# A change to a kernel

A Trainium2 kernel in Tile for eight cores. Each change is traced through the code before it is run; then its result is given, and at the end why.

## The inputs

From the reference program:

~~~python
D_MODEL = 1024
BATCH = 1
SEQ = 128
DEPTH = 2
DEC_BATCH = 1
DEC_SEQ = 256
PAST_LEN = 128
GRID_W = 64
N_MIXERS = 2
N_HYENA_LAYERS = (DEPTH + 1) // 2
N_ATTN_LAYERS = DEPTH // 2
SHORT_CONV = 3
FILTER_HIDDEN = 64
N_BANDS = 16
POS_EMB_DIM = 1 + 2 * N_BANDS
DECAY_TARGET = 1e-2
FAST_DECAY_PCT = 0.3
SLOW_DECAY_PCT = 1.5
N_HEADS = 16
HEAD_DIM = D_MODEL // N_HEADS
WIN_ROWS = 8
WIN_COLS = 16
Q_BLOCK = 128
N_GROUPS = 4
EXPERTS_PER_GROUP = 4
N_EXPERTS = N_GROUPS * EXPERTS_PER_GROUP
TOP_K = 2
D_EXPERT = 512
DEEPNORM_ALPHA = (2 * DEPTH) ** 0.25
DEEPNORM_BETA = (8 * DEPTH) ** -0.25
LN_EPS = 1e-5
kernel_name = 'hybrid_hyena_natten_hmoe_diffusion_step'
~~~

The reference program's inputs, by name, type and shape, before any split over the cores:

~~~text
x_prompt: bfloat16 [1, 128, 1024]
x_sample: bfloat16 [1, 256, 1024]
cache_k: bfloat16 [1, 1, 16, 128, 64]
cache_v: bfloat16 [1, 1, 16, 128, 64]
c: bfloat16 [1, 1024]
c_ctx: bfloat16 [1024]
w_ada: bfloat16 [2, 1024, 6144]
b_ada: bfloat16 [2, 6144]
ln_g: bfloat16 [2, 2, 1024]
ln_b: bfloat16 [2, 2, 1024]
hy_w_in: bfloat16 [1, 1024, 3072]
hy_b_in: bfloat16 [1, 3072]
hy_conv_w: bfloat16 [1, 3, 3072]
hy_conv_b: bfloat16 [1, 3072]
hy_f_w1: bfloat16 [1, 33, 64]
hy_f_b1: bfloat16 [1, 64]
hy_f_w2: bfloat16 [1, 64, 64]
hy_f_b2: bfloat16 [1, 64]
hy_f_w3: bfloat16 [1, 64, 2048]
hy_f_freq: bfloat16 [1, 64]
hy_decay: bfloat16 [1, 2048]
hy_d: bfloat16 [1, 1024]
hy_w_out: bfloat16 [1, 1024, 1024]
hy_b_out: bfloat16 [1, 1024]
na_w_qkv: bfloat16 [1, 1024, 3072]
na_b_qkv: bfloat16 [1, 3072]
na_rpb: bfloat16 [1, 16, 15, 31]
na_w_out: bfloat16 [1, 1024, 1024]
na_b_out: bfloat16 [1, 1024]
moe_w_group: bfloat16 [2, 1024, 4]
moe_b_group: bfloat16 [2, 4]
moe_w_expert: bfloat16 [2, 1024, 16]
moe_b_expert: bfloat16 [2, 16]
moe_w_up: bfloat16 [2, 16, 1024, 1024]
moe_w_down: bfloat16 [2, 16, 512, 1024]
~~~

## The kernel

This version passes the check below. Parts that the changes do not touch are left out, as marked.

~~~python
import math
import numpy as np
import ml_dtypes
import concourse.bass as bass
from concourse import mybir
BF = mybir.dt.bfloat16
F32 = mybir.dt.float32
I32 = mybir.dt.int32
ALU = mybir.AluOpType
ACTF = mybir.ActivationFunctionType
AX = mybir.AxisListType
E8 = ("core_a", "core_b", "hbm")
G8 = [list(range(8))]
ALPHA = math.sqrt(2.0)
EPS = 1e-5
TWO_PI = 2.0 * math.pi
MAGIC = 12582912.0
NEG = -1.0e30
def input_shard_spec():
    return {
        "moe_w_up": (None, E8, None, None),
        "moe_w_down": (None, E8, None, None),
    }
def _bf(a):
    return np.ascontiguousarray(a.astype(ml_dtypes.bfloat16))
def _dft(L):
    t = np.arange(L)[:, None]
    k = np.arange(L)[None, :]
    ang = 2.0 * math.pi * (k + 0.5) * t / (2 * L)
    return np.cos(ang), np.sin(ang)
def _consts():
    cS, sS = _dft(256)
    cP, sP = _dft(128)
# ... lines 34 to 43 left out
    ident = np.eye(128)
# ... lines 45 to 48 left out
    def feat(L):
        pos = np.arange(L, dtype=np.float64)[:, None]
        t = pos / (L - 1)
        bands = np.linspace(1e-4, 15, 16)
        ang = (2.0 * math.pi / L) * pos * bands
        return np.concatenate([t, np.cos(ang), -np.sin(ang)], -1), t
# ... lines 55 to 64 left out
def kernel(tc, ins, outs):
    nc = tc.nc
    ins = {k: v[:] for k, v in ins.items()}
    V, A, P, T, S = nc.vector, nc.scalar, nc.gpsimd, nc.tensor, nc.sync
    consts = [nc.inline_tensor(a, name=f"k{i}") for i, a in enumerate(_consts())]
    dft_d, id_d, mask_d, feat_d, cs_d = consts
    NOSYNC = mybir.DependencyInfo(mybir.DependencyClass.NoSync, mybir.DependencyReason.DATA)
    SYNC = mybir.DependencyInfo(mybir.DependencyClass.Sync, mybir.DependencyReason.DATA)
# ... lines 73 to 80 left out
    ):
        pid = S.partition_id()
        pidA = A.partition_id()
        pidP = P.partition_id()
        def own(n):
            return bass.ds(pid * n, n)
        def ownA(n):
            return bass.ds(pidA * n, n)
        def ownP(n):
            return bass.ds(pidP * n, n)
        def exchange(out, in_, stream=None, **kw):
            with tc.collective(replica_groups=G8, shared_outs=[out], sems=1, stream=stream) as cc:
                (r,) = cc.sems
                inc = cc.remote_dma_broadcast_einops(out, in_, remote_sem=r, **kw)
                cc.wait_inc(r, inc, acquire=[out])
        def ps(shape, dt=F32, pool=None, nm="ps"):
            pool = pool or PC
            return pool.tile(shape, dt, name=nm, tag="x")
        ident_t = W.tile([128, 128], BF, name="ident")
        ident = ident_t[:]
        prA = B.tile([18, 128], BF, name="prA")
        prF = B.tile([4, 128], BF, name="prF")
        V.memset(prF[:], 0.0)
        R_ADA = 16
        wadaA = [W.tile([128, 8, 256], BF, name=f"wadaA{l}", tag="wadaA") for l in range(2)]
        wadaB = [W.tile([128, 8, 512], BF, name=f"wadaB{l}", tag="wadaB") for l in range(2)]
        wsrc = [ins["w_ada"][l].rearrange("(t p) n -> p t n", p=128) for l in range(2)]
        featT = B.tile([33, 384], F32, name="featT", tag="mr")
        fw1 = B.tile([33, 64], BF, name="fw1")
        fw2 = B.tile([64, 64], BF, name="fw2")
        fw3 = B.tile([64, 2, 128], BF, name="fw3")
        csm = B.tile([128, 4], F32, name="csm")
        drow = B.tile([1, 128], BF, name="drow")
        decb = B.tile([128, 2, 128], BF, name="decb")
        x3 = B.tile([128, 3, 1024], BF, name="x3", tag="yrS")
        prZ = B.tile([15, 128], BF, name="prZ")
        prB = B.tile([128, 128], BF, name="prB")
        rp = B.tile([14, 128], BF, name="rp")
        ones = B.tile([128, 128], BF, name="ones")
        onesm = B.tile([128, 128], BF, name="onesm")
        S.dma_start(out=prA[0:8], in_=ins["c"][0].rearrange("(t p) -> t p", p=128))
        A.dma_start(out=ident_t[:], in_=id_d[:])
        S.dma_start(out=prA[8:16], in_=ins["c_ctx"].rearrange("(t p) -> t p", p=128))
        A.dma_start(out=prA[16:18], in_=ins["b_ada"][0][ownA(256)].rearrange("(j p) -> j p", p=128))
        for h in range(2):
            S.dma_start(out=wadaA[0][:, 4 * h : 4 * h + 4], in_=wsrc[0][:, 4 * h : 4 * h + 4, own(256)])
        A.preload_act_table_set("silu_and_others")
        S.dma_start(out=featT[:], in_=feat_d[:])
        A.dma_start(out=prF[0:1, 0:64], in_=ins["hy_f_b1"])
        S.dma_start(out=fw1[:], in_=ins["hy_f_w1"][0])
        A.dma_start(out=prF[1:2, 0:64], in_=ins["hy_f_b2"])
        A.dma_start(out=prF[2:3, 0:64], in_=ins["hy_f_freq"])
        A.dma_start(
            out=decb[:],
            in_=ins["hy_decay"][0].rearrange("(a n) -> a n", a=2)[:, ownA(128)][None].to_broadcast([128, 2, 128]),
        )
        V.memset(prB[:], 0.0)
        V.memset(rp[:], 0.0)
        V.memset(ones[:], 1.0)
        V.memset(onesm[:], 1.0 / 1024)
        chain = []
        def load(out, in_, depth=3):
            i = S.dma_start(out=out, in_=in_)
            if len(chain) >= depth:
                tc.add_manual_dep(i.ins, chain[-depth].ins.name, SYNC, reason="pace")
            chain.append(i)
            return i
        def small(out, in_):
            return S.dma_start(out=out, in_=in_)
        def big(out, in_, parts, depth=3):
            n = out.shape[1] // parts
            for i in range(parts):
                load(out[:, n * i : n * i + n], in_[:, n * i : n * i + n], depth=depth)
        R_BIN, R_CW, R_CB = 0, 3, 12
        P.dma_start(out=prZ[0:3], in_=ins["hy_b_in"][0].rearrange("(a n) -> a n", a=3)[:, ownP(128)])
        P.dma_start(out=prZ[3:12], in_=ins["hy_conv_w"][0].rearrange("j (a n) -> (j a) n", a=3)[:, ownP(128)])
        P.dma_start(out=prZ[12:15], in_=ins["hy_conv_b"][0].rearrange("(a n) -> a n", a=3)[:, ownP(128)])
        P.dma_start(out=fw2[:], in_=ins["hy_f_w2"][0])
        P.dma_start(out=csm[:], in_=cs_d[:])
        P.dma_start(out=fw3[:], in_=ins["hy_f_w3"][0].rearrange("k (a n) -> k a n", a=2)[:, :, ownP(128)])
        P.dma_start(out=drow[:], in_=ins["hy_d"][:, ownP(128)])
        R_LNG, R_LNB, R_HBO, R_NBO, R_QKV, R_AB0, R_AB1 = 0, 32, 64, 72, 80, 83, 87
        P.dma_start(out=prB[0:32], in_=ins["ln_g"].rearrange("l s (t p) -> (l s t) p", p=128))
        P.dma_start(out=prB[32:64], in_=ins["ln_b"].rearrange("l s (t p) -> (l s t) p", p=128))
        P.dma_start(out=prB[64:72], in_=ins["hy_b_out"][0].rearrange("(t p) -> t p", p=128))
        P.dma_start(out=prB[72:80], in_=ins["na_b_out"][0].rearrange("(t p) -> t p", p=128))
        P.dma_start(out=prB[80:83], in_=ins["na_b_qkv"][0].rearrange("(a n) -> a n", a=3)[:, ownP(128)])
        P.dma_start(out=prB[83:87], in_=ins["b_ada"][0, 2048:6144][ownP(512)].rearrange("(j p) -> j p", p=128))
        P.dma_start(out=prB[87:89], in_=ins["b_ada"][1, 0:2048][ownP(256)].rearrange("(j p) -> j p", p=128))
        P.dma_start(out=prB[89:93], in_=ins["b_ada"][1, 2048:6144][ownP(512)].rearrange("(j p) -> j p", p=128))
        win = W.tile([128, 8, 3, 128], BF, name="win", tag="win")
        def load_win(a):
            load(
                win[:, :, a],
                ins["hy_w_in"][0].rearrange("(t p) (a n) -> p t a n", p=128, a=3)[:, :, a, own(128)],
            )
        load(x3[:, 2], ins["x_prompt"][0])
        load_win(2)
        load(x3[:, 0:2], ins["x_sample"][0].rearrange("(t p) d -> p t d", p=128))
        load_win(1)
        load_win(0)
        big(wadaB[0], wsrc[0][:, :, 2048:6144][:, :, own(512)], 2)
        dft = W.tile([128, 2560], BF, name="dft", tag="dft")
        load(dft[:], dft_d[:])
        F_S = dft[:, 0:1024].rearrange("p (i t k) -> p i t k", i=2, t=2)
        I_S = dft[:, 1024:2048].rearrange("p (i t k) -> p i t k", i=2, t=2)
        F_P = dft[:, 2048:2304].rearrange("p (i k) -> p i k", i=2)
        I_P = dft[:, 2304:2560].rearrange("p (i k) -> p i k", i=2)
        xo = [B.tile([32, 1024], BF, name="xoS", tag="yfS"), B.tile([16, 1024], BF, name="xoP", tag="yfP")]
        small(xo[0][:], ins["x_sample"][0][own(32)])
        small(xo[1][:], ins["x_prompt"][0][own(16)])
        for h in range(2):
            small(
# ... lines 194 to 196 left out
        wr = [B.tile([128, 8, 20], BF, name=f"wr{l}") for l in range(2)]
        br = [B.tile([1, 20], BF, name=f"br{l}") for l in range(2)]
        def load_router(l):
            small(wr[l][:, :, 0:4], ins["moe_w_group"][l].rearrange("(t p) n -> p t n", p=128))
            small(wr[l][:, :, 4:20], ins["moe_w_expert"][l].rearrange("(t p) n -> p t n", p=128))
            small(br[l][:, 0:4], ins["moe_b_group"][l : l + 1])
            small(br[l][:, 4:20], ins["moe_b_expert"][l : l + 1])
        wout = [W.tile([128, 8, 1024], BF, name=f"wout{l}", tag="wout") for l in range(2)]
        big(wout[0], ins["hy_w_out"][0].rearrange("(t p) n -> p t n", p=128), 4)
        load_router(0)
        wup = [W.tile([128, 2, 8, 1024], BF, name=f"wup{l}", tag=f"wup{l}") for l in range(2)]
        wdn = [W.tile([128, 2, 4, 1024], BF, name=f"wdn{l}", tag="wdn") for l in range(2)]
        def load_up(l, e):
            big(wup[l][:, e], ins["moe_w_up"][l, e].rearrange("(t p) n -> p t n", p=128), 8)
        def load_dn(l):
            for e in range(2):
                big(wdn[l][:, e], ins["moe_w_down"][l, e].rearrange("(t p) n -> p t n", p=128), 4)
        load_up(0, 0)
        rpd = nc.dram_tensor("rpd", [14, 64 * 127], BF)
        load(rpd[:].rearrange("a (c n) -> a c n", n=127), rp[:, None, 0:127].to_broadcast([14, 64, 127]))
        load_up(0, 1)
        load_dn(0)
        big(wadaA[1], wsrc[1][:, :, own(256)], 2)
        big(wadaB[1], wsrc[1][:, :, 2048:6144][:, :, own(512)], 4)
        wqkv = W.tile([128, 8, 3, 128], BF, name="wqkv", tag="win")
        for a in (1, 0, 2):
            load(
                wqkv[:, :, a],
                ins["na_w_qkv"][0].rearrange("(t p) (a n) -> p t a n", p=128, a=3)[:, :, a, own(128)],
            )
        kc = B.tile([128, 2, 64], BF, name="kc")
        small(kc[:], ins["cache_k"][0, 0][own(2)].rearrange("h t d -> t h d"))
        vc = B.tile([128, 2, 64], BF, name="vc")
        small(vc[:], ins["cache_v"][0, 0][own(2)].rearrange("h t d -> t h d"))
        maskt = B.tile([128, 256], BF, name="maskt")
        small(maskt[:], mask_d[:])
        load_router(1)
        bias = B.tile([128, 2, 2, 256], BF, name="bias")
# ... lines 235 to 244 left out
        ST = []
        class Stream:
            pass
        for i, (nm, n, x_t) in enumerate((("S", 32, (0, 1)), ("P", 16, (2,)))):
# ... lines 249 to 252 left out
        sS, sP = ST
        order = (sP, sS)
        mods = [B.tile([128, 2, 6, 8], F32, name=f"mods{l}") for l in range(2)]
        scond = B.tile([128, 2, 8], BF, name="scond")
        pa_ = B.tile([128, 18], F32, name="pa_")
        pfc = B.tile([64, 4], F32, name="pfc")
        pzc = B.tile([128, 15], F32, name="pzc")
        pcb = B.tile([128, 96], F32, name="pcb")
        sc0 = B.tile([128, 2, 8], F32, name="sc0")
        dg = B.tile([128, 9, 128], BF, name="dg")
        zp = {}
        for s in order:
            for a in range(3):
                z = B.tile([128, s.N + 2], BF, name=f"zp{s.nm}{a}", tag=f"qk{s.nm}{a}")
# ... lines 267 to 269 left out
        def ada(l, parts):
            J = sum((2, 4)[q] for q in parts)
            pm = ps([128, J, 2], nm="pm")
            j0 = 0
            for q in parts:
                w = (wadaA, wadaB)[q][l]
                for j in range((2, 4)[q]):
                    for k in range(8):
                        T.matmul(pm[:, j0 + j], w[:, k, 128 * j : 128 * j + 128], scond[:, :, k], start=(k == 0), stop=(k == 7))
                j0 += (2, 4)[q]
            mm = B.tile([128, 2, J], F32, name=f"mm{l}{J}")
            b = pcb[:, R_AB1 : R_AB1 + 6] if l else (pcb[:, R_AB0 : R_AB0 + 4] if parts[0] else pa_[:, R_ADA : R_ADA + 2])
            V.tensor_tensor(mm[:], pm[:].rearrange("p j c -> p c j"), b[:, None, :].to_broadcast([128, 2, J]), ALU.add)
            mt = B.tile([128, 8, 2, J], F32, name=f"mt{l}{J}")
            exchange(mt[:].rearrange("p r c j -> p r (c j)"), mm[:].rearrange("p c j -> p (c j)"), repeat="R p f -> S p R f", stream="m")
            def spread(eng):
                j0 = 0
                for q in parts:
                    n_ = (2, 4)[q]
                    eng.tensor_copy(
                        mods[l][:, :, 2 * q : 2 * q + n_].rearrange("p c a b -> p c (a b)").rearrange("p c (r j) -> p c r j", j=n_),
                        mt[:, :, :, j0 : j0 + n_].rearrange("p r c j -> p c r j"),
                    )
                    j0 += n_
            return spread
        def lncol(base, l, s_):
            o = base + (l * 2 + s_) * 8
            return pcb[:, o : o + 8]
        def c2(col):
            return col[:, None, :].to_broadcast([128, 2, 8])
        def ln_mod(name, gcol, bcol, scale, shift):
            g2 = B.tile([128, 2, 8], BF, name=f"g2{name}")
            b2 = B.tile([128, 2, 8], BF, name=f"b2{name}")
            t = B.tile([128, 2, 8], F32, name=f"t2{name}")
            u_ = B.tile([128, 2, 8], F32, name=f"u2{name}")
            P.tensor_scalar_add(t[:], scale, 1.0)
            P.tensor_tensor(g2[:], t[:], c2(gcol), ALU.mult)
            P.tensor_tensor(u_[:], t[:], c2(bcol), ALU.mult)
            P.tensor_tensor(b2[:], u_[:], shift, ALU.add)
            return g2, b2
        def alpha_cols(name, l, s_):
            a = B.tile([128, 2, 8], F32, name=f"al{name}")
            P.tensor_scalar_mul(a[:, 0], lncol(R_LNG, l, s_), ALPHA)
            P.tensor_scalar_mul(a[:, 1], lncol(R_LNB, l, s_), ALPHA)
            return a[:, 0], a[:, 1]
        def mod(l, c):
            return mods[l][:, :, c]
        def bc(col, n):
            return col[:, :, None].to_broadcast([128, 8, n])
        hs = B.tile([128, 3, 128], BF, name="hs")
        hd = B.tile([128, 3, 128], BF, name="hd")
        K1 = B.tile([128, 3, 2, 128], BF, name="K1")
        K2 = B.tile([128, 3, 2, 128], BF, name="K2")
        h1 = B.tile([64, 384], F32, name="h1")
        h2 = B.tile([64, 384], BF, name="h2")
        dec = {}
        def x_transposed(s):
            s.px = []
            for half in range(2):
                px = ps([128, 4, s.N], BF, nm="px", pool=PM if s is sP else (PFS, PFP)[half])
                for k in range(4):
                    for t, tt in enumerate(s.xt):
                        c = 128 * (4 * half + k)
                        T.transpose(px[:, k, 128 * t : 128 * t + 128], x3[:, tt, c : c + 128], ident)
                s.px.append(px)
        fsc = B.tile([64, 1], F32, name="fsc")
        def sin_layer(pre, brow_, out, i):
            arg = B.tile([64, 384], F32, name=f"arg{i}", tag="yrP")
            V.tensor_scalar(arg[:], pre, pfc[:, brow_ : brow_ + 1], fsc[:], ALU.add, ALU.mult)
            m = B.tile([64, 384], F32, name=f"mr{i}", tag="mr")
            V.tensor_scalar(m[:], arg[:], MAGIC, None, ALU.add)
            V.scalar_tensor_tensor(arg[:], m[:], -MAGIC, arg[:], ALU.add, ALU.subtract)
            A.activation(out=out, in_=arg[:], func=ACTF.Sin, scale=-6.283185)
        def filter_taps(t):
            p3 = ps([128, 256], nm="p3")
            T.matmul(p3[:], h2[:, 128 * t : 128 * t + 128], fw3[:].rearrange("k a n -> k (a n)"), start=True, stop=True)
            hh = Q.tile([128, 256], F32, name="hh")
            V.tensor_tensor(hh[:], p3[:], dec[t][:], ALU.mult)
            if t != 1:
                V.tensor_tensor(hh[0:1, 0:128], hh[0:1, 0:128], drow[:], ALU.add)
            V.tensor_tensor(hs[:, t], hh[:, 0:128], hh[:, 128:256], ALU.add)
            V.tensor_tensor(hd[:, t], hh[:, 128:256], hh[:, 0:128], ALU.subtract)
        def filter_spectrum(f):
            pk = ps([128, 2, 128], nm="pk")
            for i, src in enumerate((hs, hd)):
                if f < 2:
                    for t in range(2):
                        T.matmul(pk[:, i], F_S[:, i, t, 128 * f : 128 * f + 128], src[:, t], start=(t == 0), stop=(t == 1))
                else:
                    T.matmul(pk[:, i], F_P[:, i], src[:, 2], start=True, stop=True)
            sc = 1.0 / 256 if f < 2 else 1.0 / 128
            A.mul(out=K1[:, f], in_=pk[:], mul=sc)
            A.mul(out=K2[:, f, 0], in_=pk[:, 1], mul=-sc)
            A.mul(out=K2[:, f, 1], in_=pk[:, 0], mul=sc)
        cf, ag = [None, None], [None, None]
        cq, lc = [None, None], []
        aq = [None, None]
        bgq_t = B.tile([128, 2, 8], F32, name="bgq")
        bgq = bgq_t[:]
        kcT = B.tile([128, 128], BF, name="kcT")
        def prologue():
            ppA = ps([128, 18], BF, nm="ppA")
            T.transpose(ppA[:], prA[:], ident[0:18, 0:18])
            V.tensor_copy(pa_[:], ppA[:])
            sct = B.tile([128, 16], F32, name="sct")
            A.activation(out=sct[:], in_=pa_[:, 0:16], func=ACTF.Tanh, scale=0.5)
            V.tensor_scalar(sct[:], sct[:], 0.5, 0.5, ALU.mult, ALU.add)
            V.tensor_tensor(scond[:].rearrange("p c t -> p (c t)"), sct[:], pa_[:, 0:16], ALU.mult)
            spreadA = ada(0, (0,))
            ppF = ps([64, 4], BF, nm="ppF")
            T.transpose(ppF[:], prF[:, 0:64], ident[0:4, 0:4])
            ppZ = ps([128, 16], BF, nm="ppZ")
            T.transpose(ppZ[:, 0:15], prZ[:], ident[0:15, 0:15])
            fw1f = B.tile([33, 64], F32, name="fw1f")
            V.tensor_copy(fw1f[:], fw1[:])
            p1 = ps([64, 384], nm="p1")
            T.matmul(p1[:], fw1f[:], featT[:], start=True, stop=True)
            V.tensor_copy(pfc[:], ppF[:])
            V.tensor_scalar_mul(fsc[:], pfc[:, 2:3], 1.0 / TWO_PI)
            V.tensor_copy(pzc[:], ppZ[:, 0:15])
            for a in (2, 1, 0):
                for j in range(3):
                    i = 3 * j + a
                    P.tensor_scalar_mul(dg[:, i], ident, pzc[:, R_CW + i : R_CW + i + 1])
            sin_layer(p1[:], 0, h1[:], 0)
            fw2f = B.tile([64, 64], F32, name="fw2f")
            V.tensor_copy(fw2f[:], fw2[:])
            p2 = ps([64, 384], nm="p2")
            T.matmul(p2[:], fw2f[:], h1[:], start=True, stop=True)
            x_transposed(sP)
            x_transposed(sS)
            spreadA(V)
            V.tensor_scalar_add(sc0[:], mod(0, 1), 1.0)
            modulate_x(sP)
            sin_layer(p2[:], 1, h2[:], 1)
            modulate_x(sS)
            dabs = B.tile([128, 256], F32, name="dabs")
            dfl = decb[:].rearrange("p a n -> p (a n)")
            V.scalar_tensor_tensor(dabs[:], dfl, -1.0, dfl, ALU.mult, ALU.max)
            A.preload_act_table_set("exp_and_others")
            for t in (2, 0, 1):
                d = B.tile([128, 256], F32, name=f"dec{t}", tag="vbS" if t == 0 else f"dec{t}")
                A.activation(out=d[:], in_=dabs[:], func=ACTF.Exp, scale=csm[:, t : t + 1])
                if t != 1:
                    P.tensor_scalar_mul(d[:, 128:256], d[:, 128:256], csm[:, 3:4])
                dec[t] = d
        def prologue2():
            ppB = ps([128, 128], BF, nm="ppB")
            T.transpose(ppB[:], prB[:], ident)
            V.tensor_copy(pcb[:], ppB[:, 0:96])
            ada(0, (1,))(P)
            cf[0] = ln_mod("f0", lncol(R_LNG, 0, 0), lncol(R_LNB, 0, 0), mod(0, 4), mod(0, 3))
            ag[0] = alpha_cols("f0", 0, 0)
            ag[1] = alpha_cols("f1", 1, 0)
            aq[:] = alpha_cols("q", 0, 1)
        def modulate_x(s):
            s.xm = B.tile([128, 8, s.N], BF, name=f"xm{s.nm}", tag=f"hid{s.nm}")
            for k in range(4):
                sc, sh = sc0[:, s.i, k : k + 1], mods[0][:, s.i, 0, k : k + 1]
                V.tensor_scalar(s.xm[:, k], s.px[0][:, k], sc, sh, ALU.mult, ALU.add)
                sc, sh = sc0[:, s.i, 4 + k : 5 + k], mods[0][:, s.i, 0, 4 + k : 5 + k]
                A.activation(out=s.xm[:, 4 + k], in_=s.px[1][:, k], func=ACTF.Identity, scale=sc, bias=sh)
        def first_residual(s):
            n = s.n
            xoT = B.tile([128, 8, n], F32, name=f"xoT{s.nm}", tag="dec1" if s is sS else "dec2")
            pxo = ps([128, 8, n], BF, nm="pxo")
            for k in range(8):
                T.transpose(pxo[:, k], xo[s.i][:, 128 * k : 128 * k + 128], ident[0:n, 0:n])
            A.mul(out=xoT[:], in_=pxo[:], mul=ALPHA)
            gb = B.tile([128, 8], F32, name=f"gb{s.nm}")
            P.tensor_tensor(gb[:], mods[0][:, s.i, 2], pcb[:, R_HBO : R_HBO + 8], ALU.mult)
            s.Rr = B.tile([128, 8, n], BF, name=f"Rr0{s.nm}", tag=f"Rr{s.nm}")
            P.tensor_tensor(s.Rr[:], xoT[:], bc(gb[:], n), ALU.add)
        def hyena(s):
            N, i = s.N, s.i
            nt = N // 128
            fs = (0, 1) if s is sS else (2,)
            def zmm(a):
                pz = ps([128, N], pool=PM, nm="pz")
                for k in range(8):
                    T.matmul(pz[:], win[:, k, a], s.xm[:, k], start=(k == 0), stop=(k == 7))
                bcol = pzc[:, R_BIN + a : R_BIN + a + 1]
                if s is sP:
                    V.tensor_scalar(zp[s.nm, a][:, 1 : N + 1], pz[:], bcol, None, ALU.add)
                else:
                    A.activation(out=zp[s.nm, a][:, 1 : N + 1], in_=pz[:], func=ACTF.Identity, bias=bcol)
            def conv(a):
                pcv = ps([128, N], pool=PM, nm="pcv")
                for j in range(3):
                    T.matmul(pcv[:], dg[:, 3 * j + a], zp[s.nm, a][:, j : j + N], start=(j == 0), stop=(j == 2))
                return pcv, pzc[:, R_CB + a : R_CB + a + 1]
            zmm(2)
            if s is sP:
                filter_taps(2)
            yield (1.7 if s is sS else 1.4), 0.0, False
            zmm(1)
            pcv, cb = conv(2)
            vs = B.tile([128, N], F32, name=f"vs{s.nm}", tag=f"cb{s.nm}")
            A.activation(out=vs[:], in_=pcv[:], func=ACTF.Identity, bias=cb)
            if s is sP:
                filter_spectrum(2)
                filter_taps(0)
                filter_taps(1)
            yield (1.4 if s is sS else 0.8), 0.0, False
            zmm(0)
            pcv, cb = conv(1)
            u = B.tile([128, N], BF, name=f"u{s.nm}")
            V.scalar_tensor_tensor(u[:], pcv[:], cb, vs[:], ALU.add, ALU.mult)
            if s is sP:
                filter_spectrum(0)
                filter_spectrum(1)
                prologue2()
            yield (1.4 if s is sS else 1.4), 0.4, False
            pu = ps([128, nt, 128], BF, nm="pu")
            for t in range(nt):
                T.transpose(pu[:, t], u[:, 128 * t : 128 * t + 128], ident)
            ut = B.tile([128, nt, 128], BF, name=f"ut{s.nm}")
            V.tensor_copy(ut[:], pu[:])
            pcv, cb = conv(0)
            x0s = B.tile([128, N], F32, name=f"x0{s.nm}", tag=f"cd{s.nm}")
            A.activation(out=x0s[:], in_=pcv[:], func=ACTF.Identity, bias=cb)
            yield 0.5, 0.2, False
            AB = B.tile([128, len(fs), 2, 2, 128], BF, name=f"AB{s.nm}")
            for fi, f in enumerate(fs):
                pU = ps([128, 2, 128], nm="pU")
                for i_ in range(2):
                    for t in range(nt):
                        Fm = F_S[:, i_, t, 128 * f : 128 * f + 128] if s is sS else F_P[:, i_]
                        T.matmul(pU[:, i_], Fm, ut[:, t], start=(t == 0), stop=(t == nt - 1))
                V.tensor_tensor(AB[:, fi, 0], pU[:], K1[:, f], ALU.mult)
                V.tensor_tensor(AB[:, fi, 1], pU[:], K2[:, f], ALU.mult)
            yield 0.4, 0.7, False
            py = ps([128, N], pool=s.pf, nm="py")
            cnt, tot = 0, 4 * len(fs)
            for fi in range(len(fs)):
                for i_ in range(2):
                    for h in range(2):
                        Im = I_S[:, i_, fi] if s is sS else I_P[:, i_]
                        T.matmul(py[:], AB[:, fi, i_, h], Im, start=(cnt == 0), stop=(cnt == tot - 1))
                        cnt += 1
            yx = B.tile([128, 8, s.n], BF, name=f"yx{s.nm}")
            V.tensor_tensor(yx[:].rearrange("p r i -> p (r i)"), py[:], x0s[:], ALU.mult)
            s.mix_in = yx
            yield (1.0 if s is sS else 0.4), 0.3, False
        def layer_norm(s, po, gcol, Rr, g, b, pe):
            n = s.n
            big_ = s is sS
            bn = lambda ap: ap[:, None, :].to_broadcast([128, 8, n])
            def t(shape, dt, nm):
                return B.tile(shape, dt, name=nm, tag=f"{nm}{s.nm}")
# ... lines 520 to 530 left out
            y, w, rstd = t([128, n], F32, "y0"), t([128, n], F32, "w0"), t([128, n], BF, "rstd")
            A.copy(out=mean[:], in_=pst[:, 0:n])
            A.activation(out=msq[:], in_=pst[:, 0:n], func=ACTF.Square)
            V.tensor_tensor(v1[:], vb[:, :, 0:n], bn(mean), ALU.subtract)
            V.scalar_tensor_tensor(var[:], pst[:, n : 2 * n], EPS, msq[:], ALU.add, ALU.subtract)
# ... lines 536 to 549 left out
        def residual(s, g, b):
            n = s.n
            P.tensor_tensor(s.nn[:], s.v1[:], s.bn(s.rstd), ALU.mult)
            Rr = B.tile([128, 8, n], BF, name="Rr", tag=f"Rr{s.nm}")
            tmp = B.tile([128, 8, n], BF, name="Rt", tag=f"Rt{s.nm}")
            P.tensor_tensor(tmp[:], s.nn[:], bc(g, n), ALU.mult)
            P.tensor_tensor(Rr[:], tmp[:], bc(b, n), ALU.add)
            s.Rr = Rr
        def gather(s):
            n = s.n
            hT = B.tile([128, 8, 8 * n], BF, name="hT", tag=f"hT{s.nm}")
            exchange(hT[:], s.h[:].rearrange("p k i -> p (k i)"), repeat="R p f -> S p R f", stream=("h", s.nm))
            s.hT = hT[:].rearrange("p r (k i) -> p r k i", k=8)
        def mixer_out(s, l):
            n, i = s.n, s.i
            yT = B.tile([128, 8, n], BF, name=f"yT{l}{s.nm}")
            exchange(yT[:], s.mix_in[:], rearrange="R p S f -> S p R f", stream=("y", s.nm))
            if l == 0:
                first_residual(s)
            yield (0.4 if l == 0 else 0.0), 1.5, False
            po = ps([128, 8, n], pool=s.pf, nm="po")
            for m in range(8):
                for k in range(8):
                    T.matmul(po[:, m], wout[l][:, k, 128 * m : 128 * m + 128], yT[:, k], start=(k == 0), stop=(k == 7))
            yield from layer_norm(s, po, mods[l][:, i, 2], s.Rr, cf[l][0][:, i], cf[l][1][:, i], 1.7)
            gather(s)
            yield 0.3, (2.6 if s is sS else 2.2), False
            yield from router(s, l)
        def router(s, l):
            n, h = s.n, s.h
            L = ps([n, 20], nm="L")
            for k in range(8):
                T.matmul(L[:], h[:, k], wr[l][:, k], start=(k == 0), stop=False)
            T.matmul(L[:], ones[0:1, 0:n], br[l][:], start=False, stop=True)
            def sm(shape, nm):
                return B.tile(shape, F32, name=nm, tag=f"{nm}{s.nm}")
# ... lines 586 to 591 left out
            L = lg
            V.tensor_reduce(t[:, 0:1], L[:, 0:4], op=ALU.max, axis=AX.X, negate=True)
            A.activation(out=eg[:], in_=L[:, 0:4], func=ACTF.Exp, bias=t[:, 0:1], accum_out=t[:, 1:2])
            V.tensor_scalar(ng[:], L[:, 0:4], t[:, 0:1], 0.0, ALU.add, ALU.is_lt)
            V.scalar_tensor_tensor(
                em[:], ng[:, :, None].to_broadcast([n, 4, 4]), -1e30, L[:, 4:20].rearrange("p (g j) -> p g j", g=4), ALU.mult, ALU.add
            )
            V.max(t8[:], fe)
            V.tensor_scalar_mul(t[:, 2:3], t8[:, 0:1], -1.0)
            A.activation(out=ee[:], in_=fe, func=ACTF.Exp, bias=t[:, 2:3])
            V.scalar_tensor_tensor(ee[:], fe, t8[:, 1:2], ee[:], ALU.is_ge, ALU.mult)
            V.reduce_sum(t[:, 3:4], ee[:], axis=AX.X)
# ... lines 604 to 612 left out
        def comb_rows(s):
            n = s.n
            cd = B.tile([n, 2, 8, n], BF, name="cd", tag=f"cd{s.nm}")
            for e in range(2):
                P.tensor_tensor(cd[:, e], ident[0:n, None, 0:n].to_broadcast([n, 8, n]), s.cw[:, :, e : e + 1].to_broadcast([n, 8, n]), ALU.mult)
            pcbb = ps([128, 2, s.N], nm="pcbb")
            for e in range(2):
                T.matmul(pcbb[:, e], ones[0:n, :], cd[:, e].rearrange("p r i -> p (r i)"), start=True, stop=True)
            s.cb = B.tile([128, 2, s.N], BF, name="cb", tag=f"cb{s.nm}")
            A.copy(out=s.cb[:], in_=pcbb[:])
        def moe(s, l, hook=None):
            N, n = s.N, s.n
            J = 1 if s is sS else 2
            hid = B.tile([128, 2, 4, N], BF, name="hid", tag=f"hid{s.nm}")
            fl = lambda ap: ap.rearrange("p j n -> p (j n)")
            late = []
            def scale(e, j0):
                for j in range(j0, j0 + J):
                    V.tensor_tensor(hid[:, e, j], hid[:, e, j], s.cb[:, e], ALU.mult)
            def gate(e, j0, pab):
                th = Q.tile([128, J, N], F32, name="th", tag="th")
                A.activation(out=th[:], in_=pab[:, 0], func=ACTF.Tanh, scale=0.5)
                sg = Q.tile([128, J, N], BF, name="sg", tag="sg")
                V.scalar_tensor_tensor(fl(sg[:]), fl(th[:]), 1.0, fl(pab[:, 0]), ALU.add, ALU.mult)
                V.tensor_tensor(fl(hid[:, e, j0 : j0 + J]), fl(sg[:]), fl(pab[:, 1]), ALU.mult)
                if have:
                    scale(e, j0)
                else:
                    late.append((e, j0))
            c_ = 0
            have = False
            prev = None
            for e in range(2):
                for j0 in range(0, 4, J):
# ... lines 647 to 654 left out
                    prev = (e, j0, pab)
                    yield 2.15, 0.0, True
                    c_ += 1
                    if c_ == 3:
                        comb_rows(s)
                        have = True
                        for a in late:
                            scale(*a)
                        yield 0.4, 0.0, True
                    if hook and c_ == hook[0]:
                        hook[1]()
                        yield 1.4, 0.0, True
            gate(*prev)
            pieces = 2 if s is sS else 1
            F = 8 // pieces
            G = 512 // N
            fT = ps([128, 8, n], pool=s.pf, nm="fT")
            ysa = B.tile([128, pieces, 8, F, n], BF, name="ys", tag=f"ys{s.nm}")
            yra = B.tile([128, pieces, 8, F * n], BF, name="yr", tag=f"yr{s.nm}")
            def evict(q, f0, pd):
                o = ysa[:, q, :, f0 : f0 + G].rearrange("p r f i -> p f r i")
                src = pd[:].rearrange("p f (r i) -> p f r i", r=8)
                if (f0 // G) % 2:
                    A.copy(out=o, in_=src)
                else:
                    V.tensor_copy(o, src)
                if f0 + G == F:
                    exchange(yra[:, q], ysa[:, q].rearrange("p r f i -> p r (f i)"), rearrange="R p S f -> S p R f", stream=("z", s.nm, q))
            prev = None
            for q in range(pieces):
                for f0 in range(0, F, G):
                    if prev:
                        yield 2.15, 0.0, True
                    pd = ps([128, G, N], pool=PM, nm="pd")
                    for g in range(G):
                        c = 128 * (F * q + f0 + g)
                        for e in range(2):
                            for j in range(4):
                                T.matmul(pd[:, g], wdn[l][:, e, j, c : c + 128], hid[:, e, j], start=(e + j == 0), stop=(e == 1 and j == 3))
                    if prev:
                        evict(*prev)
                    prev = (q, f0, pd)
            evict(*prev)
            yield 2.15, 2.6, True
            for q in range(pieces):
                for r in range(8):
                    T.matmul(fT[:, F * q : F * q + F].rearrange("p a b -> p (a b)"), ident, yra[:, q, r], start=(r == 0), stop=(r == 7))
            s.fT = fT
        def attention(s):
            N, n, i = s.N, s.n, s.i
            while cq[0] is None:
                yield 0.0, 0.5, False
            yield from layer_norm(s, s.fT, mods[0][:, i, 5], s.Rr, cq[0][:, i], cq[1][:, i], 1.0 if s is sS else 0.5)
            gather(s)
            residual(s, aq[0], bgq[:, i])
            yield 0.3, (4.8 if s is sS else 3.8), False
            qk = [None] * 3
            for a in (1, 0, 2):
# ... lines 713 to 716 left out
                qk[a] = B.tile([128, N], BF, name="qk", tag=f"qk{s.nm}{a}")
                if a == 0:
                    V.tensor_scalar(qk[a][:], pq[:], b, 0.125, ALU.add, ALU.mult)
                else:
                    A.activation(out=qk[a][:], in_=pq[:], func=ACTF.Identity, bias=b)
            yield (3.3 if s is sS else 1.8), 0.3, False
            units = [(h, q) for q in range(N // 128) for h in range(2)]
            w = 384 if s is sS else 128
            nk = w // 128
            po = ps([128, N], pool=s.pf, nm="pao")
            U = [dict() for _ in units]
            def score(u):
# ... lines 729 to 738 left out
                st = B.tile([128, 4], F32, name="ast", tag=f"ast{s.nm}{u}")
                V.tensor_reduce(st[:, 1:2], sp[:], op=ALU.max, axis=AX.X, negate=True)
                pr = Q.tile([128, w], BF, name=f"apr{w}")
                A.activation(out=pr[:], in_=sp[:], func=ACTF.Exp, bias=st[:, 1:2], accum_out=st[:, 2:3])
                U[u].update(st=st, pr=pr)
            def probs(u):
# ... lines 745 to 747 left out
                dgn = Q.tile([128, 128], BF, name=f"dgn{s.nm}")
# ... lines 749 to 752 left out
                pts = Q.tile([128, nk, 128], BF, name=f"pts{w}")
                if h:
                    V.tensor_copy(pts[:], pt[:])
                else:
                    A.copy(out=pts[:], in_=pt[:])
                U[u]["pts"] = pts
            def mix(u):
                h, q = units[u]
                hs_, qs = slice(64 * h, 64 * h + 64), slice(128 * q, 128 * q + 128)
                for c in range(nk):
                    vt = vv[:, c, hs_] if (c < 2 and s is sS) else (vc[:, h] if s is sS else vv[:, 0, hs_])
                    T.matmul(po[hs_, qs], vt, U[u]["pts"][:, c], start=(c == 0), stop=(c == nk - 1))
            score(0)
            score(1)
            srcs = [qk[2][:, 0:128], qk[2][:, 128:256]] if s is sS else [qk[2][:], qk[1][:]]
            vv = B.tile([128, 2, 128], BF, name=f"vv{s.nm}")
            pv = ps([128, 2, 128], BF, nm="pv")
            for t in range(2):
                T.transpose(pv[:, t], srcs[t], ident)
            A.copy(out=vv[:], in_=pv[:])
            s.vv = vv
            yield 1.0, 1.2, False
# ... lines 775 to 781 left out
            ao = B.tile([128, 8, n], BF, name=f"ao{s.nm}")
# ... lines 783 to 785 left out
        def kv_out():
            kvA = W.tile([128, 8, 256], BF, name="kvA", tag="dft")
            exchange(kvA[:], sP.vv[:].rearrange("p a n -> p (a n)"), repeat="R p f -> S p R f", stream="m")
            kvv = kvA[:].rearrange("p r (a h d) -> p r a h d", a=2, h=2)
            for i in range(2):
                for hh in range(2):
                    S.dma_start(out=outs[3 - i][0, 0].rearrange("(r h) t d -> t r h d", h=2)[:, :, hh], in_=kvv[:, :, i, hh])
        yg = W.tile([32, 2, 8, 1024], BF, name="yg", tag="wup0")
        def final(s):
            n = s.n
            yield from layer_norm(s, s.fT, mods[1][:, s.i, 5], s.Rr, lncol(R_LNG, 1, 1), lncol(R_LNB, 1, 1), 1.0 if s is sS else 0.5)
            yield 0.3, (2.8 if s is sS else 2.2), False
            yf = B.tile([n, 1024], BF, name=f"yf{s.nm}", tag=f"yf{s.nm}")
            for half in range(2):
                pf = ps([n, 512], BF, nm="pf")
                for k in range(4):
                    T.transpose(pf[:, 128 * k : 128 * k + 128], s.h[:, 4 * half + k], ident)
                if half:
                    V.tensor_copy(yf[:, 512:1024], pf[:])
                else:
                    A.copy(out=yf[:, 0:512], in_=pf[:])
            yga = yg[0:n, s.i]
            exchange(yga, yf[:], repeat="R p f -> S p R f", stream=("c", s.nm))
            S.dma_start(out=outs[1 - s.i][0].rearrange("(r i) d -> i r d", r=8), in_=yga)
            yield 1.0, 0.0, False
        def layer1_cols():
            ada(1, (0, 1))(P)
            lc.extend(
                [
                    ln_mod("f1", lncol(R_LNG, 1, 0), lncol(R_LNB, 1, 0), mod(1, 4), mod(1, 3)),
                    ln_mod("q", lncol(R_LNG, 0, 1), lncol(R_LNB, 0, 1), mod(1, 1), mod(1, 0)),
                ]
            )
            P.tensor_tensor(bgq_t[:], mod(1, 2), c2(pcb[:, R_NBO : R_NBO + 8]), ALU.mult)
            P.tensor_tensor(bgq_t[:], bgq_t[:], c2(aq[1]), ALU.add)
            cf[1], cq[:] = lc[0], lc[1]
            pkc = ps([128, 128], BF, nm="pkc")
            T.transpose(pkc[:], kc[:].rearrange("p h d -> p (h d)"), ident)
            A.copy(out=kcT[:], in_=pkc[:])
        def stream(s):
            first = s is sP
            yield from hyena(s)
            yield from mixer_out(s, 0)
            yield from moe(s, 0, None if first else (1, layer1_cols))
            yield from attention(s)
            yield from mixer_out(s, 1)
            yield from moe(s, 1, (2, kv_out) if first else None)
            yield from final(s)
        def weave(gens):
            now = 0.0
            st = [[0.0, False, g] for g in gens]
            while st:
                ready = [x for x in st if x[0] <= now + 1e-9]
                if not ready:
                    now = min(x[0] for x in st)
                    continue
                ready.sort(key=lambda x: x[1])
                x = ready[0]
                try:
                    pe, lat, bulk = next(x[2])
                except StopIteration:
                    st.remove(x)
                    continue
                now += pe
                x[0], x[1] = now + lat, bulk
        ET = mybir.EngineType
        with tc.manual_schedule(engines={ET.PE, ET.DVE, ET.Activation}):
            prologue()
            weave([stream(sP), stream(sS)])
~~~

## The check

Each version is built for the chip and then run in the instruction-level simulator with its race detector on. The run must end, and the outputs must be finite and agree with the reference within bounds. A version can fail by a data race, a semaphore race, a deadlock, NaN or inf, wrong values, a read of memory that it has not written, or a refusal by the build. The simulator fills memory that was never written with NaN and refuses most reads of bytes that still belong to an earlier tile. Tile gives a tile its slot at its first write; tiles of one tag take their slots in the order in which the code first writes them, while other ready work may be reordered; a deadlock over slots is found when the kernel is built. The race detector takes semaphore waits and drains, with what follows from them, as order. Queue order serves between TensorE's matmuls and transposes, except in the row-tile case below; on another engine it does not order a compute instruction's write after an earlier compute instruction's read, whatever the distance. It also counts as data races, when nothing orders them, two engines on one PSUM bank and 32-partition quadrant, reads included; two matmuls from different row tiles of one tiling mode into one bank and quadrant; and two Pool instructions in which different Q7 cores both read or both write the same 16 partitions, the cores being counted from each operand's start partition. A wait on an engine's compute instruction covers its earlier compute instructions. Most reads of SBUF or PSUM bytes last written under another tensor's name are refused, padding included.

## Change 1, to the kernel above

~~~diff
--- before.py
+++ after.py
@@ -124,16 +124,16 @@
         A.dma_start(out=prA[16:18], in_=ins["b_ada"][0][ownA(256)].rearrange("(j p) -> j p", p=128))
         for h in range(2):
             S.dma_start(out=wadaA[0][:, 4 * h : 4 * h + 4], in_=wsrc[0][:, 4 * h : 4 * h + 4, own(256)])
-        A.preload_act_table_set("silu_and_others")
+        A.dma_start(
+            out=decb[:],
+            in_=ins["hy_decay"][0].rearrange("(a n) -> a n", a=2)[:, ownA(128)][None].to_broadcast([128, 2, 128]),
+        )
+        A.preload_act_table_set("exp_and_others")
         S.dma_start(out=featT[:], in_=feat_d[:])
         A.dma_start(out=prF[0:1, 0:64], in_=ins["hy_f_b1"])
         S.dma_start(out=fw1[:], in_=ins["hy_f_w1"][0])
         A.dma_start(out=prF[1:2, 0:64], in_=ins["hy_f_b2"])
         A.dma_start(out=prF[2:3, 0:64], in_=ins["hy_f_freq"])
-        A.dma_start(
-            out=decb[:],
-            in_=ins["hy_decay"][0].rearrange("(a n) -> a n", a=2)[:, ownA(128)][None].to_broadcast([128, 2, 128]),
-        )
         V.memset(prB[:], 0.0)
         V.memset(rp[:], 0.0)
         V.memset(ones[:], 1.0)
@@ -152,22 +152,14 @@
             for i in range(parts):
                 load(out[:, n * i : n * i + n], in_[:, n * i : n * i + n], depth=depth)
         R_BIN, R_CW, R_CB = 0, 3, 12
+        P.dma_start(out=csm[:], in_=cs_d[:])
         P.dma_start(out=prZ[0:3], in_=ins["hy_b_in"][0].rearrange("(a n) -> a n", a=3)[:, ownP(128)])
         P.dma_start(out=prZ[3:12], in_=ins["hy_conv_w"][0].rearrange("j (a n) -> (j a) n", a=3)[:, ownP(128)])
         P.dma_start(out=prZ[12:15], in_=ins["hy_conv_b"][0].rearrange("(a n) -> a n", a=3)[:, ownP(128)])
         P.dma_start(out=fw2[:], in_=ins["hy_f_w2"][0])
-        P.dma_start(out=csm[:], in_=cs_d[:])
         P.dma_start(out=fw3[:], in_=ins["hy_f_w3"][0].rearrange("k (a n) -> k a n", a=2)[:, :, ownP(128)])
         P.dma_start(out=drow[:], in_=ins["hy_d"][:, ownP(128)])
         R_LNG, R_LNB, R_HBO, R_NBO, R_QKV, R_AB0, R_AB1 = 0, 32, 64, 72, 80, 83, 87
-        P.dma_start(out=prB[0:32], in_=ins["ln_g"].rearrange("l s (t p) -> (l s t) p", p=128))
-        P.dma_start(out=prB[32:64], in_=ins["ln_b"].rearrange("l s (t p) -> (l s t) p", p=128))
-        P.dma_start(out=prB[64:72], in_=ins["hy_b_out"][0].rearrange("(t p) -> t p", p=128))
-        P.dma_start(out=prB[72:80], in_=ins["na_b_out"][0].rearrange("(t p) -> t p", p=128))
-        P.dma_start(out=prB[80:83], in_=ins["na_b_qkv"][0].rearrange("(a n) -> a n", a=3)[:, ownP(128)])
-        P.dma_start(out=prB[83:87], in_=ins["b_ada"][0, 2048:6144][ownP(512)].rearrange("(j p) -> j p", p=128))
-        P.dma_start(out=prB[87:89], in_=ins["b_ada"][1, 0:2048][ownP(256)].rearrange("(j p) -> j p", p=128))
-        P.dma_start(out=prB[89:93], in_=ins["b_ada"][1, 2048:6144][ownP(512)].rearrange("(j p) -> j p", p=128))
         win = W.tile([128, 8, 3, 128], BF, name="win", tag="win")
         def load_win(a):
             load(
@@ -179,6 +171,14 @@
         load(x3[:, 0:2], ins["x_sample"][0].rearrange("(t p) d -> p t d", p=128))
         load_win(1)
         load_win(0)
+        S.dma_start(out=prB[0:32], in_=ins["ln_g"].rearrange("l s (t p) -> (l s t) p", p=128))
+        S.dma_start(out=prB[32:64], in_=ins["ln_b"].rearrange("l s (t p) -> (l s t) p", p=128))
+        S.dma_start(out=prB[64:72], in_=ins["hy_b_out"][0].rearrange("(t p) -> t p", p=128))
+        S.dma_start(out=prB[72:80], in_=ins["na_b_out"][0].rearrange("(t p) -> t p", p=128))
+        S.dma_start(out=prB[80:83], in_=ins["na_b_qkv"][0].rearrange("(a n) -> a n", a=3)[:, own(128)])
+        S.dma_start(out=prB[83:87], in_=ins["b_ada"][0, 2048:6144][own(512)].rearrange("(j p) -> j p", p=128))
+        S.dma_start(out=prB[87:89], in_=ins["b_ada"][1, 0:2048][own(256)].rearrange("(j p) -> j p", p=128))
+        S.dma_start(out=prB[89:93], in_=ins["b_ada"][1, 2048:6144][own(512)].rearrange("(j p) -> j p", p=128))
         big(wadaB[0], wsrc[0][:, :, 2048:6144][:, :, own(512)], 2)
         dft = W.tile([128, 2560], BF, name="dft", tag="dft")
         load(dft[:], dft_d[:])
@@ -364,6 +364,7 @@
         cf, ag = [None, None], [None, None]
         cq, lc = [None, None], []
         aq = [None, None]
+        late = []
         bgq_t = B.tile([128, 2, 8], F32, name="bgq")
         bgq = bgq_t[:]
         kcT = B.tile([128, 128], BF, name="kcT")
@@ -387,6 +388,16 @@
             V.tensor_copy(pfc[:], ppF[:])
             V.tensor_scalar_mul(fsc[:], pfc[:, 2:3], 1.0 / TWO_PI)
             V.tensor_copy(pzc[:], ppZ[:, 0:15])
+            dabs = B.tile([128, 256], F32, name="dabs")
+            dfl = decb[:].rearrange("p a n -> p (a n)")
+            V.scalar_tensor_tensor(dabs[:], dfl, -1.0, dfl, ALU.mult, ALU.max)
+            for t in (2, 0, 1):
+                d = B.tile([128, 256], F32, name=f"dec{t}", tag="vbS" if t == 0 else f"dec{t}")
+                A.activation(out=d[:], in_=dabs[:], func=ACTF.Exp, scale=csm[:, t : t + 1])
+                if t != 1:
+                    P.tensor_scalar_mul(d[:, 128:256], d[:, 128:256], csm[:, 3:4])
+                dec[t] = d
+            A.preload_act_table_set("silu_and_others")
             for a in (2, 1, 0):
                 for j in range(3):
                     i = 3 * j + a
@@ -394,30 +405,22 @@
             sin_layer(p1[:], 0, h1[:], 0)
             fw2f = B.tile([64, 64], F32, name="fw2f")
             V.tensor_copy(fw2f[:], fw2[:])
+            x_transposed(sP)
             p2 = ps([64, 384], nm="p2")
             T.matmul(p2[:], fw2f[:], h1[:], start=True, stop=True)
-            x_transposed(sP)
             x_transposed(sS)
             spreadA(V)
             V.tensor_scalar_add(sc0[:], mod(0, 1), 1.0)
             modulate_x(sP)
             sin_layer(p2[:], 1, h2[:], 1)
             modulate_x(sS)
-            dabs = B.tile([128, 256], F32, name="dabs")
-            dfl = decb[:].rearrange("p a n -> p (a n)")
-            V.scalar_tensor_tensor(dabs[:], dfl, -1.0, dfl, ALU.mult, ALU.max)
-            A.preload_act_table_set("exp_and_others")
-            for t in (2, 0, 1):
-                d = B.tile([128, 256], F32, name=f"dec{t}", tag="vbS" if t == 0 else f"dec{t}")
-                A.activation(out=d[:], in_=dabs[:], func=ACTF.Exp, scale=csm[:, t : t + 1])
-                if t != 1:
-                    P.tensor_scalar_mul(d[:, 128:256], d[:, 128:256], csm[:, 3:4])
-                dec[t] = d
         def prologue2():
             ppB = ps([128, 128], BF, nm="ppB")
             T.transpose(ppB[:], prB[:], ident)
             V.tensor_copy(pcb[:], ppB[:, 0:96])
-            ada(0, (1,))(P)
+            late.append(ada(0, (1,)))
+        def prologue3():
+            late[0](V)
             cf[0] = ln_mod("f0", lncol(R_LNG, 0, 0), lncol(R_LNB, 0, 0), mod(0, 4), mod(0, 3))
             ag[0] = alpha_cols("f0", 0, 0)
             ag[1] = alpha_cols("f1", 1, 0)
@@ -459,25 +462,22 @@
                     T.matmul(pcv[:], dg[:, 3 * j + a], zp[s.nm, a][:, j : j + N], start=(j == 0), stop=(j == 2))
                 return pcv, pzc[:, R_CB + a : R_CB + a + 1]
             zmm(2)
-            if s is sP:
-                filter_taps(2)
             yield (1.7 if s is sS else 1.4), 0.0, False
             zmm(1)
             pcv, cb = conv(2)
             vs = B.tile([128, N], F32, name=f"vs{s.nm}", tag=f"cb{s.nm}")
             A.activation(out=vs[:], in_=pcv[:], func=ACTF.Identity, bias=cb)
             if s is sP:
-                filter_spectrum(2)
-                filter_taps(0)
-                filter_taps(1)
+                filter_taps(2)
             yield (1.4 if s is sS else 0.8), 0.0, False
             zmm(0)
             pcv, cb = conv(1)
             u = B.tile([128, N], BF, name=f"u{s.nm}")
             V.scalar_tensor_tensor(u[:], pcv[:], cb, vs[:], ALU.add, ALU.mult)
             if s is sP:
-                filter_spectrum(0)
-                filter_spectrum(1)
+                filter_spectrum(2)
+                filter_taps(0)
+                filter_taps(1)
                 prologue2()
             yield (1.4 if s is sS else 1.4), 0.4, False
             pu = ps([128, nt, 128], BF, nm="pu")
@@ -498,6 +498,11 @@
                         T.matmul(pU[:, i_], Fm, ut[:, t], start=(t == 0), stop=(t == nt - 1))
                 V.tensor_tensor(AB[:, fi, 0], pU[:], K1[:, f], ALU.mult)
                 V.tensor_tensor(AB[:, fi, 1], pU[:], K2[:, f], ALU.mult)
+            if s is sP:
+                filter_spectrum(0)
+                filter_spectrum(1)
+            else:
+                A.preload_act_table_set("exp_and_others")
             yield 0.4, 0.7, False
             py = ps([128, N], pool=s.pf, nm="py")
             cnt, tot = 0, 4 * len(fs)
@@ -565,6 +570,8 @@
             yT = B.tile([128, 8, n], BF, name=f"yT{l}{s.nm}")
             exchange(yT[:], s.mix_in[:], rearrange="R p S f -> S p R f", stream=("y", s.nm))
             if l == 0:
+                if s is sP:
+                    prologue3()
                 first_residual(s)
             yield (0.4 if l == 0 else 0.0), 1.5, False
             po = ps([128, 8, n], pool=s.pf, nm="po")
@@ -661,9 +668,8 @@
                         for a in late:
                             scale(*a)
                         yield 0.4, 0.0, True
-                    if hook and c_ == hook[0]:
-                        hook[1]()
-                        yield 1.4, 0.0, True
+                    if hook and c_ in hook:
+                        yield hook[c_](), 0.0, True
             gate(*prev)
             pieces = 2 if s is sS else 1
             F = 8 // pieces
@@ -809,7 +815,12 @@
             S.dma_start(out=outs[1 - s.i][0].rearrange("(r i) d -> i r d", r=8), in_=yga)
             yield 1.0, 0.0, False
         def layer1_cols():
-            ada(1, (0, 1))(P)
+            late.append(ada(1, (0, 1)))
+            pkc = ps([128, 128], BF, nm="pkc")
+            T.transpose(pkc[:], kc[:].rearrange("p h d -> p (h d)"), ident)
+            A.copy(out=kcT[:], in_=pkc[:])
+        def layer1_cols2():
+            late[1](V)
             lc.extend(
                 [
                     ln_mod("f1", lncol(R_LNG, 1, 0), lncol(R_LNB, 1, 0), mod(1, 4), mod(1, 3)),
@@ -819,17 +830,14 @@
             P.tensor_tensor(bgq_t[:], mod(1, 2), c2(pcb[:, R_NBO : R_NBO + 8]), ALU.mult)
             P.tensor_tensor(bgq_t[:], bgq_t[:], c2(aq[1]), ALU.add)
             cf[1], cq[:] = lc[0], lc[1]
-            pkc = ps([128, 128], BF, nm="pkc")
-            T.transpose(pkc[:], kc[:].rearrange("p h d -> p (h d)"), ident)
-            A.copy(out=kcT[:], in_=pkc[:])
         def stream(s):
             first = s is sP
             yield from hyena(s)
             yield from mixer_out(s, 0)
-            yield from moe(s, 0, None if first else (1, layer1_cols))
+            yield from moe(s, 0, None if first else {1: lambda: layer1_cols() or 1.4, 4: lambda: layer1_cols2() or 0.0})
             yield from attention(s)
             yield from mixer_out(s, 1)
-            yield from moe(s, 1, (2, kv_out) if first else None)
+            yield from moe(s, 1, {2: lambda: kv_out() or 0.0} if first else None)
             yield from final(s)
         def weave(gens):
             now = 0.0
~~~

### Trace

1. Hunks in order. (a) The `decb` load moves up on the Activation queue, and the first table preload becomes `exp_and_others`. (b) The `csm` load goes first on the Pool queue. The eight `prB` loads leave Pool for SP, after `load_win(0)`, with `own` replacing `ownP`. (c) A kernel-level list `late` is added. (d) `dabs` and the three `dec` tiles are built earlier in `prologue`, followed by a `silu_and_others` preload. `x_transposed(sP)` goes before `p2`. (e) `prologue2` only appends the spread closure, and `prologue3` runs it on VectorE. (f) In `hyena` the taps and spectra of the filter move one or more stages later, and S's stage 5 gains an exp preload. (g) `mixer_out` calls `prologue3` for sP at layer 0. (h) The hook of `moe` becomes a dict. (i) `layer1_cols` is split in two, with the second half at `c_ == 4`.

2. Hunk (a). Is `decb` still complete before its read? Its only reader is `V.scalar_tensor_tensor(dabs[:], dfl, -1.0, dfl, ...)`, and Tile tracks that read against the DMA. The access uses `ownA`, so the register belongs to the issuing queue. Under the first preload the activations are `Tanh` for `sct` and then three `Exp`. The Trainium skill's page on ScalarE's activation LUTs lists both exp and tanh in `exp_and_others`. The two `Sin` layers follow the `silu_and_others` preload, as they did before. The functions printed between that and S's exp preload are Identity and the scaling copies, which the same page calls filler in every set.

3. Hunk (b). The row views are unchanged: 32+32+8+8+3+4+2+4 = 93 rows out of 128. `V.memset(prB[:], 0.0)` still precedes the loads in the code, so rows 93 to 127 hold zero and the loads come after it as tracked writes. `own(128)`, `own(512)` and `own(256)` use `pid` from `S.partition_id()`, the right engine. No cast or accumulate is involved (tiles are BF, and the same queue kind loads `prA` in the same row form), so a DMA from SP is legal. Can SP block itself? The paced loads before wait on earlier loads only, and `prB` waits on a memset that depends on nothing later. No cycle.

4. Hunk (c), names. `moe` has its own `late = []`, holding tuples. Does that capture the closures? `layer1_cols` and `prologue2` are defined in `kernel`, so they bind the kernel's list; `scale(*a)` iterates the local one. Appends: `prologue2` gives index 0 and `layer1_cols` gives index 1. sP's hyena stage 3 precedes S's `moe`, so `late[0]` and `late[1]` are the intended spreads.

5. Hunk (d). `d` is written by `A.activation`, whose inputs `dabs` (VectorE, just above) and `csm` (Pool DMA) have writers. The Pool multiply then rewrites columns 128 to 255, and `filter_taps` reads later. Tags `vbS`, `dec1` and `dec2` see `dec` first and their later owners afterwards: `xoT` is written in `first_residual`. For PSUM, `x_transposed(sP)` takes two PM tiles and `p2` one PC tile. The order of PC tiles stays ppA, pm, ppF, ppZ, p1, p2, since sS's px use PFS and PFP. No slot wait is turned round.

6. Hunk (f) is the serious one: S's stage 5 reads `K1[:, f]` for f = 0 and 1, and those are now written in sP's stage 5. Could `weave` trace S first? Run it. P1: now 1.4. P2: 2.2. P3: 3.6, P due at 4.0. S1: 5.3. P4: 5.8, due 6.0. S2: 7.2. P5: 7.6, due 8.3, and here `filter_spectrum(0)` and `(1)` are written. S3: 9.0, due 9.4. P6: 9.4, due 9.7. S4: 9.9, due 10.1. P's first part of `mixer_out`: 10.3. S5 then reads K1 and K2. The writer comes before the reader in code, so Tile makes VectorE wait for ScalarE.

7. The rest of the filter. P2 runs `filter_taps(2)` and P3 runs `filter_spectrum(2)`, and P5 reads `K1[:, 2]`. P3 writes `hs` and `hd` at 0 and 1, and P5's spectra read them. `h2` and all three `dec` come from `prologue`. `dec2` is last read in P2, while sP's `xoT` overwrites that slot only at 9.9 or later. `dec1` is last read in P3, before S's `first_residual`.

8. Hunks (e) and (g). In P3, `pcb` is copied before `ada(0, (1,))` reads `pcb[:, R_AB0 : R_AB0 + 4]`. At sP's `mixer_out`, `prologue3` runs before `first_residual` reads `mods[0][:, s.i, 2]`, and before `layer_norm` needs `cf[0]` after the yield. S's first use is traced later. The spread writes channels 2 to 5 through `p c (r j)` with j = 4: 4·8 = 32 = 8·4, so the shapes agree. Both sides are F32 SBUF, and `spreadA(V)` has the same form.

9. Does holding VectorE at that copy create a cycle? It waits for the stream "m" exchange traced in P3, which needs `mm`, an earlier VectorE instruction on every core. `mt04` has its own name and no later owner. Nothing the exchange needs is behind the copy on VectorE in the printed lines, so it finishes.

10. Hunks (h) and (i). For S, J = 1 and `c_` runs 1 to 8: at 1 `layer1_cols() or 1.4` yields 1.4, at 3 `comb_rows`, at 4 the second half yields 0.0. For sP at layer 1, J = 2, `c_` runs 1 to 4 and `kv_out` fires at 2. `None` is guarded by `if hook and`. At `c_ == 4`, `late[1](V)` writes `mods[1]` before `ln_mod` reads it; `aq[1]` was set in `prologue3`. `kcT` is written at `c_ == 1`, before S's attention.

11. The new wait: sP's attention polls `while cq[0] is None: yield 0.0, 0.5, False`, and `cq` now appears three trips later. Does the polling starve S? Each poll pushes P 0.5 beyond now, so S, ready, gets its turn. No endless loop.

12. Could the changed interleaving make sP need `wdn[1]` while S still has `wdn[0]` reads to trace (tag `wdn`; the pool's depth is left out)? Delaying `cq` holds sP back while S advances: after `c_ == 4` S has 4 up trips and then 4 `pd` groups, against 7 up trips after the old hook. P's attention yields carry gaps of 3.8 and 1.2, which S's trips of 2.15 fill. The shift favours S finishing first. Some attention yields are left out, so the exact count is not formed. S overtaking is harmless, as sP has finished its layer-0 reads by then. `kv_out`'s 0.0 comes after all of this; its `dft` slot was last read in S's hyena.

13. Weighing: no fault was found on the printed lines. The riskiest new access is S's read of K1 and K2 for f = 0 and 1, closed by `filter_spectrum(0)` and `(1)` in sP's stage 5 by 7.6, ahead of S's stage 5 at 10.3. What remains is the left-out pool depths and yields. The forecast is that the version passes.

Verdict before the run: it passes the check (chance of passing: 86 in 100).

### Result

The version passed the check.

## Why change 1 passed

A near version read memory that it had not written, or went out of bounds:

~~~text
concourse.bass_interp.WorkerFailure: Worker process crashed during simulation: 1 (exit code 1), 2 (exit code 1), 3 (exit code 1), 4 (exit code 1), 5 (exit code 1), 6 (exit code 1), 7 (exit code 1), 8 (exit code 1)
Worker 1 raised RuntimeError: Attempt to read data for sbuf tensor mods0_294 (id: 45) accessed memory that's uninitialized
(The other workers' errors are in this exception's `raised`, and on stderr.)
~~~

From that version to this one:

~~~diff
--- before.py
+++ after.py
@@ -504,5 +504,4 @@
             else:
                 A.preload_act_table_set("exp_and_others")
-                prologue3()
             yield 0.4, 0.7, False
             py = ps([128, N], pool=s.pf, nm="py")
@@ -572,4 +571,6 @@
             exchange(yT[:], s.mix_in[:], rearrange="R p S f -> S p R f", stream=("y", s.nm))
             if l == 0:
+                if s is sP:
+                    prologue3()
                 first_residual(s)
             yield (0.4 if l == 0 else 0.0), 1.5, False
~~~

The place most easily broken is the split of `prologue2`. It now only appends `ada(0, (1,))`'s closure, and channels 2 to 5 of `mods[0]` are written when `prologue3` runs `late[0](V)`. Before that, `spreadA(V)` has written only channels 0 and 1.

Outside `prologue3` itself, the first reader in code order is sP's `first_residual`, through `P.tensor_tensor(gb[:], mods[0][:, s.i, 2], ...)`. The `yield` values put sP's first part of `mixer_out` at 9.9, while S's fifth hyena stage starts at 10.3.

In the near version `prologue3()` stood in that S stage, so the read at 9.9 was traced before the write at 10.3. Its message, "sbuf tensor mods0_294 ... uninitialized", names this tensor; the reading instruction is not printed, but among the printed lines the `gb` read is the only one of channels 2 to 5 traced before that stage. `cf[0]` would not have failed earlier: sP asks for it only after its 1.5 gap.

Here `if s is sP: prologue3()` stands directly ahead of `first_residual(s)` in the same generator, so no interleaving can part them. The deciding rule comes from the code and the check: Tile orders a read after writes already traced, and the simulator refuses most reads of unwritten bytes, the read of `mods0` in the message among them.

S's later reads, `cf[0]` and `aq` follow that call. `K1` and `K2` for f = 0 and 1 are written at sP's stage 5, traced from 7.2, before S's at 10.3.

The trace in hindsight. Step 8 decided it: `prologue3` runs before `first_residual` reads `mods[0][:, s.i, 2]`. Step 6's clock, recounted, agrees and also gives the near version's order, 9.9 against 10.3. Step 13 named the `K1` read as riskiest; the near run shows the `mods` read was the place that had actually broken.

The pass settles step 12's open doubt about `wdn` slots for the build, which rested on left-out yields and an unseen pool depth. Step 2's account of the activation tables between the preloads needs no left-out `layer_norm` or `router` line, since sP reaches `layer_norm` at 11.8 or later and S's exp preload is traced at 10.3. That `silu_and_others` serves `Sin` is taken over from the kernel before the change, and a simulator pass does not settle it for the chip (not run).

To carry over. When a deferred write is moved into one of several interleaved generators, run the interleaving with its real yield values and check that the write is traced before the first reader in every generator; a call directly ahead of the first reader in the same generator is safe for that reader.
